# A change to a kernel

A Trainium2 kernel in raw Bass for eight cores. Each change is traced through the code before it is run; then its result is given, and at the end why.

## The inputs

From the reference program:

~~~python
D_MODEL = 1024
BATCH = 32
SEQ = 256
DEPTH = 1
DEC_BATCH = 4
DEC_SEQ = 2048
PAST_LEN = 512
GRID_W = 64
N_HEADS = 8
HEAD_DIM = 64
D_ATT = N_HEADS * HEAD_DIM
N_POOL_GROUPS = 4
POOL_WINDOWS = (2, 4, 8, 16)
D_POOL = 512
POOL_GROUP_DIM = D_POOL // N_POOL_GROUPS
N_BRANCHES = 2
D_IN = D_POOL + 3 * D_ATT + N_BRANCHES * D_MODEL
D_FF = 2816
NA_KH = 8
NA_KW = 16
Q_BLOCK = 128
N_MOD = 9
EPS = 1e-6
NEG = -1e30
kernel_name = "hybrid_pool_natten_macaron_step"
def setup_inputs(seed: int = 0) -> dict:
    key = jax.random.key(seed)
    ks = jax.random.split(key, 32)
    f32 = jnp.float32
    def nrm(k, shape, scale=1.0):
        return jax.random.normal(k, shape, f32) * scale
    def gain(k, shape):
        return 1.0 + 0.1 * jax.random.normal(k, shape, f32)
    D = D_MODEL
    return {
        "x_prompt": nrm(ks[0], (BATCH, SEQ, D)),
        "x_sample": nrm(ks[1], (DEC_BATCH, DEC_SEQ, D)),
        "cache_k": nrm(ks[2], (DEC_BATCH, DEPTH, PAST_LEN, N_HEADS, HEAD_DIM)),
        "cache_v": nrm(ks[3], (DEC_BATCH, DEPTH, PAST_LEN, N_HEADS, HEAD_DIM)),
        "c": nrm(ks[4], (DEC_BATCH, D)),
        "c_ctx": nrm(ks[5], (D,)),
        "w_ada": nrm(ks[6], (DEPTH, D, N_MOD * D), D ** -0.5),
        "b_ada": nrm(ks[7], (DEPTH, N_MOD * D), 0.02),
        "g_ff1": gain(ks[8], (DEPTH, D)),
        "w_ff1_in": nrm(ks[9], (DEPTH, D, 2 * D_FF), D ** -0.5),
        "w_ff1_out": nrm(ks[10], (DEPTH, D_FF, D), D_FF ** -0.5),
        "g_mix": gain(ks[11], (DEPTH, D)),
        "w_in": nrm(ks[12], (DEPTH, D, D_IN), D ** -0.5),
        "q_gain": gain(ks[13], (DEPTH, HEAD_DIM)),
        "k_gain": gain(ks[14], (DEPTH, HEAD_DIM)),
        "w_pool": nrm(ks[15], (DEPTH, N_POOL_GROUPS, POOL_GROUP_DIM, POOL_GROUP_DIM), POOL_GROUP_DIM ** -0.5),
        "pool_scale": gain(ks[16], (DEPTH, D_POOL)),
        "rpb": nrm(ks[17], (DEPTH, N_HEADS, 2 * NA_KH - 1, 2 * NA_KW - 1), 0.1),
        "w_br_pool": nrm(ks[18], (DEPTH, D_POOL, D), D_POOL ** -0.5),
        "w_br_att": nrm(ks[19], (DEPTH, D_ATT, D), D_ATT ** -0.5),
        "w_out": nrm(ks[20], (DEPTH, D, D), D ** -0.5),
        "g_ff2": gain(ks[21], (DEPTH, D)),
        "w_ff2_in": nrm(ks[22], (DEPTH, D, 2 * D_FF), D ** -0.5),
        "w_ff2_out": nrm(ks[23], (DEPTH, D_FF, D), D_FF ** -0.5),
    }
~~~

## The kernel

This version passes the check below. Parts that the changes do not touch are left out, as marked.

~~~python
import contextlib
import numpy as np
import concourse.bass as bass
import concourse.mybir as mybir
from concourse.bass_utils import run_bass_kernel_spmd
F32 = mybir.dt.float32
BF16 = mybir.dt.bfloat16
AF = mybir.ActivationFunctionType
ALU = mybir.AluOpType
D = 1024
DFF = 2816
NJ = DFF // 128
NBLK = NJ // 2
# ... lines 14 to 17 left out
NOWN = NTOK_P + NTOK_S
# ... lines 19 to 26 left out
TT_ALL = [(0, 512, 0), (512, 512, 0), (1024, 512, 1), (1536, 512, 1), (2048, 256, 1)]
# ... lines 28 to 52 left out
def weight_units():
    units = []
    units += [("ada", u) for u in range(36)]
    for which in range(2):
# ... lines 57 to 60 left out
    units += [("wo", u) for u in range(4)]
# ... lines 62 to 65 left out
class Ring:
    def __init__(self, banks):
        self.banks = banks
        self.i = 0
    def next(self):
        b = self.banks[self.i % len(self.banks)]
        self.i += 1
        return b
class Norm:
    def __init__(self, i, stage, tile, sq, sc, mo, bufs=2):
        self.i = i
        self.stage = stage
        self.tile = tile
        self.sq = [sq[c % len(sq)] for c in range(8)]
        self.sc = [sc[c % len(sc)] for c in range(8)]
        self.mo = [mo[c % len(mo)] for c in range(8)]
# ... lines 82 to 88 stand in the diff
    alive = True
    for cost in main:
        m += cost
        while alive and s * total_main < m * total_side:
            try:
                s += next(side)
            except StopIteration:
                alive = False
    for _ in side:
        pass
def weave_gen(main, total_main, side, total_side):
    m = s = 0.0
    alive = True
    for cost in main:
        m += cost
        yield cost
        while alive and s * total_main < m * total_side:
            try:
                c = next(side)
            except StopIteration:
                alive = False
                break
            s += c
            yield c
    for c in side:
        yield c
def chain(*gens):
    for g in gens:
        for c in g:
            yield c
def run_all(gen):
    for _ in gen:
        pass
class Order:
# ... lines 123 to 126 left out
        self.bank = {}
# ... lines 128 to 134 left out
    def put(self, *step, bank=None):
        assert step not in self.nth, step
        self.nth[step] = self.kinds.get(step[0], 0)
        self.kinds[step[0]] = self.nth[step] + 1
        if bank is not None:
            self.bank[step] = bank
        self.steps.append(step)
    def after(self, *step):
        return self.nth[step] + 1
    def total(self, kind):
        return self.kinds[kind]
    def weight_sequence(self):
# ... lines 147 to 158 left out
        def wo(half):
# ... lines 160 to 173 left out
        for nm in ("q", "k", "p", "v"):
            win(0, nm)
        for nm in ("q", "k", "v"):
# ... lines 177 to 199 left out
    def give_back(self, *tag):
        self.free.append(self.slot[self.wpos[tag]])
        self.load()
def norm_order(o, nm, stat_banks, gap=0):
    i = nm.i
    for c in range(8):
        o.put("sq", i, c)
        yield 1
    for _ in range(gap):
        yield 1
    o.put("stat", i, bank=stat_banks.next())
    for _ in range(gap - 1):
        yield 1
    o.put("rstd", i)
    yield 1
    for c in range(8):
        o.put("sc", i, c)
        if gap:
            yield 1
            if c:
                o.put("mod", i, c - 1)
        else:
            o.put("mod", i, c)
            yield 1
# ... lines 224 to 229 stand in the diff
        o.give_back("ada", u)
def ff_order(o, which, tiles, rings, side):
    def pump(k):
        while k > 0 and side:
            try:
                next(side[0][1])
                k -= 1
            except StopIteration:
                side.pop(0)
    ntt = len(tiles)
    items = [(b, step) for b in range(NBLK) for step in range(ntt)]
    prev = None
    for cur in items + [None]:
        b, step = cur if cur else (NBLK, 0)
        first, last = which == 0 and b == 0, b >= NBLK - 1
        while side and side[0][0] <= step and not last:
# ... lines 246 to 249 left out
        def gate_up(jj):
# ... lines 251 to 253 left out
            o.put(*gu, bank=(rings["A"].next(), rings["A"].next()))
            if riders:
                o.put(*o.rider[gu], bank=rings["DN"].next())
                if jj == 1:
                    o.give_back("ada", riders[jj][0])
        if cur:
            gate_up(0)
            pump(3)
            if first and step + 1 < ntt:
                run_all(norm_order(o, NORMS[step + 1], rings["B"]))
            if first and step == 1:
                bank = rings["C"].next()
                ada_order(o, range(8, 12), bank)
                o.put("adaev", 8, 4, bank=bank)
                o.put("der", 2)
        for m in range(8):
# ... lines 270 to 272 left out
            if prev:
                o.put("dn", which, prev[0], tiles[prev[1]], m, bank=rings["DN"].next())
                if which == 1 and prev[0] == NBLK - 1:
                    o.put("out", tiles[prev[1]], m)
# ... lines 277 to 279 left out
            o.give_back("ffu", which, b)
        if prev and which == 0 and prev[0] == NBLK - 1:
# ... lines 282 to 288 stand in the diff
                o.put("mixconst")
            if which == 0 and prev[0] == 9:
                for i in range(3, 9):
                    o.put("der", i)
        prev = cur
    return side
def qk_order(o, half, nm, dense, stat):
    tiles = HALF_TILES[half] + ((4,) if half == 1 and nm == "k" else ())
    late = []
    for t in tiles:
        for hp in range(4):
            o.put("qk", half, nm, t, hp, bank=dense.next())
            late.append((half, nm, t, hp))
            if len(late) > 1:
                o.put("qkn", *late.pop(0), bank=stat.next())
            yield 2.0 * TT_ALL[t][1] / 512
    for u in range(2):
        o.give_back("win", half, nm, u)
    for x in late:
        o.put("qkn", *x, bank=stat.next())
def v_order(o, half, dense):
    o.put("vones", half)
    for i in range(NKV[half] // 128):
        o.put("v", half, i, bank=dense.next())
        yield 1.75
    for u in range(2):
        o.give_back("win", half, "v", u)
def pool_mix_order(o, half, g, dense):
    for ti in range(2):
        o.put("pmix", half, g, ti, bank=dense.next())
def p_order(o, half, dense, keep):
    late = []
    for g in range(4):
        if half == 0 and g == 0:
            o.put("ppad")
        if half == 1:
            o.put("phalo", g, bank=dense.next())
            yield 0.5
        for ti in range(2):
            o.put("p", half, g, ti, bank=dense.next())
            yield 1.75
        if g % 2 == 1:
            o.give_back("win", half, "p", g // 2)
        o.put("psum", half, g, 0)
        yield 0.25
        for x in late:
            pool_mix_order(o, half, x, dense)
        late = []
        for lvl in range(1, g + 1):
            o.put("psum", half, g, lvl)
            yield 0.25
        o.put("pedge", half, g)
        yield 0.25
        o.put("pdiff", half, g)
        yield 0.25
        if not keep:
            late.append(g)
    yield 0.25
    yield 0.25
    for x in late:
        pool_mix_order(o, half, x, dense)
# ... lines 350 to 396 left out
def merge_order(o, half, dense, jps):
    for jp in jps:
        for bb in range(2):
            for ti in range(2):
                for x in range(2):
                    o.put("gate", half, 2 * jp + bb, ti, x, bank=dense.next())
                    yield 1.75
                    o.put("br", half, 2 * jp + bb, ti, x, bank=dense.next())
                    yield 0.9
        for tag in ("g0", "br", "g1"):
            o.give_back(tag, half, jp)
def wo_order(o, half, dense):
    for ti in range(2):
        for m in range(8):
            o.put("wo", half, ti, m, bank=dense.next())
            yield 1.75
    for mu in range(4):
        o.give_back("wo", half, mu)
def make_order():
    o = Order()
    rings = {"A": Ring([0, 1, 2, 3]), "B": Ring([4, 5]), "C": Ring([6, 7]), "DN": Ring([4, 5, 6, 7])}
    o.put("xload", 0)
    o.load()
    for c in range(8):
        o.put("sq", 0, c)
    bank = rings["C"].next()
    ada_order(o, range(0, 4), bank)
    o.put("stat", 0, bank=rings["B"].next())
    ada_order(o, range(4, 8), bank)
    for t in (1, 2, 3, 4):
        o.put("xload", t)
    o.put("rstd", 0)
    for c in range(8):
        o.put("sc", 0, c)
    o.put("adaev", 0, 8, bank=bank)
    o.put("der", 0)
    o.put("der", 1)
# ... lines 434 to 444 stand in the diff
          ctx_order(o), 32.0)
    d3 = Ring([6, 7])
    weave(weave_gen(merge_order(o, 0, d3, range(4)), 64.0, p_order(o, 1, d3, True), 23.0), 108.0,
# ... lines 448 to 450 left out
    d4 = Ring([0, 1, 2, 3, 6, 7])
    for g in range(4):
        pool_mix_order(o, 1, g, d4)
    run_all(merge_order(o, 1, d4, [0]))
    run_all(wo_order(o, 0, d4))
    o.put("xreload", 2)
    o.put("xreload", 3)
    weave(merge_order(o, 1, d4, [1, 2, 3]), 64.0,
          chain(norm_order(o, NORMS[10], rings["B"], gap=4), norm_order(o, NORMS[11], rings["B"], gap=4)), 52.0)
    wg = wo_order(o, 1, d4)
    for _ in range(8):
        next(wg)
    weave(wg, 14.0, norm_order(o, NORMS[12], rings["B"], gap=4), 20.0)
    left = ff_order(o, 1, (0, 1, 2, 3), rings, [(3, norm_order(o, NORMS[13], rings["B"], gap=4))])
    assert not left and o.loaded == len(o.wseq)
# ... lines 466 to 470 left out
    def wait_ge(self, sem, value):
        if value > self.passed.get(sem.name, 0):
            self.passed[sem.name] = value
            self.e.wait_ge(sem, value)
# ... lines 475 to 493 left out
def build_program():
# ... lines 495 to 512 left out
    yo = dout("yoT", [128, 8, NOWN])
# ... lines 514 to 517 left out
    after, total, BANK = o.after, o.total, o.bank
    with es:
# ... lines 520 to 523 left out
        sig = {name: sem(name) for name in SIGNALS}
        ld_x = [sem("ld_x%d" % i) for i in range(10)]
        ld_w = [sem("ld_w%d" % i) for i in range(NSLOT)]
        spilled = [sem("spilled%d" % i) for i in range(4)]
# ... lines 528 to 531 left out
        def mem(off, nbytes, dtype, pattern=None, **dims):
            assert off % 4 == 0 and nbytes % 4 == 0 and off + nbytes <= NARENA * 4
            v = arena_t[:, off // 4:(off + nbytes) // 4]
            if dtype == BF16:
                v = v.bitcast(BF16)
            if pattern is not None:
                v = v.rearrange(pattern, **dims)
            return v
# ... lines 540 to 544 left out
        XT = [take(16384, F32, "p (c t) -> p c t", c=8) for _ in range(4)]
# ... lines 546 to 551 left out
        DER = take(576, F32, "p (i c k) -> p i c k", i=9, c=8)
# ... lines 553 to 566 left out
        oX = [0, 16384, 32768, 49152]
        oS = top[0]
        oYT = oS + 8192
        oRS = oYT + 8192
        oTB = oRS + 4096
        oF = oTB + 4096
        oXH = oF + 8192
        oG = oXH + 8256
        XH = mem(oXH, 8192, F32, "p (c t) -> p c t", c=8)
        RS = mem(oRS, 4096, F32, "p (s t) -> p s t", s=2)
# ... lines 577 to 591 stand in the diff
        KNF = mem(oG + 8192, 8192, F32, "p (s t) -> p s t", s=4)
        VST = mem(oG + 16384, 8192, F32, "p (s t) -> p s t", s=4)
        PRC = mem(oG + 24576, 4096, BF16, "p (s h t) -> p s h t", s=2, h=2)
        PRW = mem(oG, 10240, BF16, "p (s h t) -> p s h t", s=2, h=2)
# ... lines 596 to 625 stand in the diff
            if st[0] == "sq":
                name = "sq_" + NORMS[st[1]].sq[st[2]]
                SQ_AT[st[1:]] = (sig[name], cnt.add(name))
            elif st[0] == "sc":
                name = "sc_" + NORMS[st[1]].sc[st[2]]
                SC_AT[st[1:]] = (sig[name], cnt.add(name))
            elif st[0] == "mod":
                name = "xn_" + NORMS[st[1]].mo[st[2]]
                MOD_AT[st[1:]] = (sig[name], cnt.add(name))
            elif st[0] in ("psum", "pedge"):
                PS_AT[st] = cnt.add("ps")
            elif st[0] == "adaev":
# ... lines 638 to 640 left out
            elif st[0] == "adap":
# ... lines 642 to 648 left out
        def norm_of(stage, t):
            return 5 * stage + t
        def normed(q, i):
            for c in range(8):
                q.wait_ge(*MOD_AT[i, c])
# ... lines 654 to 661 left out
        def unit_done(tag):
# ... lines 663 to 670 left out
                return sig["dn"], after("dn", tag[1], tag[2], last_tile(tag[1]), 7)
# ... lines 672 to 683 left out
            return sig["wom"], after("wo", tag[1], 1, 2 * tag[2] + 1)
# ... lines 685 to 694 left out
        for n in range(16):
            sq, hp = ctx_at(n)
            ATT_AT[0, hp, sq // 2] = (sig["cat"], after("cturn", n))
# ... lines 698 to 700 left out
        def tile_ready(q, i, c):
            stage, t = NORMS[i].stage, NORMS[i].tile
            if stage == 0:
                q.wait_ge(ld_x[2 * t + c // 4], 16)
            elif stage == 1:
                q.wait_ge(sig["up"], after("gu", 0, NBLK - 1, t, 1))
                q.wait_ge(sig["y"], after("dn", 0, NBLK - 1, t, c))
            else:
# ... lines 709 to 717 stand in the diff
        @block.tensor
        def tensor_program(e):
            q = Queue(e)
# ... lines 721 to 725 left out
            def dense(b, w, cs, t, i, done, rider=None):
                n = TT_ALL[t][1]
                for kc in range(8):
                    q.wait_ge(*MOD_AT[i, kc])
                    mm = e.matmul(bank_ap(b)[:, 0:n], lhsT=w[:, kc, cs], rhs=xnview(kc, t),
                                  start=kc == 0, stop=kc == 7)
                    if rider:
                        _kind, u, bb = rider
                        if kc == 0:
                            take_bank(BANK[rider], sig["mod"], ADA_AT[u, bb])
                            unit_landed(q, ("ada", u))
                        am = e.matmul(bank_ap(BANK[rider])[:, 0:2],
# ... lines 738 to 742 left out
            def ada(u):
                group, units = next((g, n) for g, n in ADA_GROUPS if g <= u < g + n)
                b = BANK["ada", u]
                if u == group:
                    take_bank(b, sig["mod"], ADA_AT[u, 1])
# ... lines 748 to 756 left out
            def stat(i):
# ... lines 758 to 765 left out
                mm.then_inc(sig["stat"], 1)
# ... lines 767 to 777 left out
            def dn(which, b, t, m):
# ... lines 779 to 787 left out
                mm.then_inc(sig["dn"], 1)
# ... lines 789 to 803 left out
            def v(half, i):
# ... lines 805 to 810 left out
                for kc in range(8):
                    tag = ("win", half, "v", kc // 4)
                    unit_landed(q, tag)
                    q.wait_ge(*MOD_AT[norm_of(1, tk // 512), kc])
# ... lines 815 to 817 left out
            def phalo(g):
# ... lines 819 to 823 left out
                for kc in range(8):
                    q.wait_ge(*MOD_AT[norm_of(1, 4), kc])
# ... lines 826 to 844 left out
            def cs(n):
                sq, hp = ctx_at(n)
                for h in range(2):
                    take_bank(h, sig["cexp"], n + 1)
                q.wait_ge(sig["qn"], after("qkn", 0, "q", sq // 2, hp))
                q.wait_ge(sig["kcast"], 4 * (sq // 2) + hp + 1)
# ... lines 851 to 858 left out
            def cpv(n):
                sq, hp = ctx_at(n)
# ... lines 861 to 863 left out
                q.wait_ge(sig["vb"], after("v", 0, 2 * sq + 1))
# ... lines 865 to 938 left out
            def br(half, j, ti, x):
# ... lines 940 to 944 left out
                for kc in range(4):
# ... lines 946 to 949 left out
                    mm = e.matmul(bank_ap(b), lhsT=unit_view(tag)[:, 4 * x + kc, j % 2 * 128:j % 2 * 128 + 128],
                                  rhs=src[:, kc, ti * 512:(ti + 1) * 512], start=kc == 0, stop=kc == 3)
                mm.then_inc(sig["br"], 1)
            def wo(half, ti, m):
                b = BANK["wo", half, ti, m]
                take_bank(b, sig["wo"], after("wo", half, ti, m))
                tag = ("wo", half, m // 2)
                unit_landed(q, tag)
                for j in range(8):
                    q.wait_ge(sig["mrg"], merge_turn(half, j, ti) + 1)
                    mm = e.matmul(bank_ap(b), lhsT=unit_view(tag)[:, j, m % 2 * 128:m % 2 * 128 + 128],
                                  rhs=MRG[half][j][:, ti * 512:(ti + 1) * 512], start=j == 0, stop=j == 7)
                mm.then_inc(sig["wom"], 1)
            do = dict(ada=ada, stat=stat, gu=gu, dn=dn, qk=qk, qkn=qkn, v=v, phalo=phalo, p=p, pmix=pmix, cs=cs,
                      cpv=cpv, cturn=cturn, ls=ls, lpv=lpv, lturn=lturn, gate=gate, br=br, wo=wo)
# ... lines 965 to 968 left out
        def scalar_program(e):
# ... lines 970 to 972 left out
            def sq(i, c):
                if NORMS[i].sq[c] != "a":
# ... lines 975 to 981 stand in the diff
                if i >= 2:
                    for c in range(8):
                        q.wait_ge(*SC_AT[i - 2, c])
                q.wait_ge(sig["consts"], 2)
                q.wait_ge(sig["stat"], i + 1)
                e.activation(out=r, in_=bank_ap(BANK["stat", i])[:, 0:n], func=AF.Ln, bias=EPSC,
                             scale=1.0).then_inc(sig["ln"], 1)
                q.wait_ge(sig["ln"], i + 1)
                e.activation(out=r, in_=r, func=AF.Exp, scale=-0.5).then_inc(sig["rstd"], 1)
            def mod(i, c):
                nm = NORMS[i]
                if nm.mo[c] != "a":
                    return
# ... lines 995 to 1001 stand in the diff
                n = TT_ALL[t][1]
                k = after("gu", which, b, t, jj)
# ... lines 1004 to 1007 left out
                e.activation(out=SIL[:, (k - 1) % 2, 0:n], in_=bank_ap(BANK["gu", which, b, t, jj][0])[:, 0:n],
                             func=AF.Silu).then_inc(sig["sil"], 1)
            def qk(half, nm, t, hp):
                n = TT_ALL[t][1]
# ... lines 1012 to 1014 left out
                e.activation(out=SQ[:, (k - 1) % 2, 0:n], in_=bank_ap(BANK["qk", half, nm, t, hp])[:, 0:n],
                             func=AF.Square).then_inc(sig["qsq"], 1)
            def qkn(half, nm, t, hp):
                n = TT_ALL[t][1]
# ... lines 1019 to 1022 left out
                e.activation(out=r, in_=bank_ap(BANK["qkn", half, nm, t, hp])[:, 0:n], func=AF.Ln, bias=EPSC,
# ... lines 1024 to 1026 left out
            def v(half, i):
# ... lines 1028 to 1032 left out
                e.activation(out=VST[:, i % 4, :], in_=bank_ap(BANK["v", 0, i]), func=AF.Copy).then_inc(sig["vst"], 1)
            def pmix(half, g, ti):
# ... lines 1035 to 1038 left out
                e.activation(out=YT[:, g, ti * 512:(ti + 1) * 512], in_=bank_ap(BANK["pmix", half, g, ti]),
                             func=AF.Identity, scale=PSC[:, g:g + 1]).then_inc(sig["yt"], 1)
# ... lines 1041 to 1054 left out
            def lexp(n, g):
# ... lines 1056 to 1061 left out
                elif n >= 2:
# ... lines 1063 to 1067 left out
            def gate(half, j, ti, x):
# ... lines 1069 to 1073 left out
                e.activation(out=SG[:, turn % 2 * 2 + x, :], in_=bank_ap(BANK["gate", half, j, ti, x]), func=AF.Tanh,
                             scale=0.5).then_inc(sig["tanh"], 1)
            do = dict(sq=sq, rstd=rstd, mod=mod, gu=gu, qk=qk, qkn=qkn, v=v, pmix=pmix, cexp=cexp, ebexp=ebexp,
# ... lines 1077 to 1081 left out
        def vector_program(e):
# ... lines 1083 to 1089 left out
            def sq(i, c):
                if NORMS[i].sq[c] != "v":
# ... lines 1092 to 1105 stand in the diff
                if nm.mo[c] != "v":
                    return
# ... lines 1108 to 1114 stand in the diff
            def adaev(group, units):
                b, b0, nb = BANK["adaev", group, units], 2 * group, 2 * units
                q.wait_ge(sig["ld_bada"], 16)
                q.wait_ge(sig["ada"], after("ada", group + units - 1))
                for k in range(2):
                    ev = e.tensor_tensor(out=MODT[:, b0:b0 + nb, k],
                                         in0=bank_ap(b)[:, 0:2 * nb].rearrange("p (b k) -> p b k", k=2)[:, :, k],
                                         in1=BADA[:, b0:b0 + nb], op=ALU.add)
                ev.then_inc(sig["mod"], 1)
            def adap(u, bb):
# ... lines 1125 to 1127 left out
                e.tensor_scalar(out=MODT[:, k, :], in0=bank_ap(BANK["adap", u, bb])[:, 0:2],
                                scalar1=BADA[:, k:k + 1], scalar2=None, op0=ALU.add).then_inc(sig["mod"], 1)
            def der(i):
                src = MODT[:, i * 8:(i + 1) * 8, :]
                q.wait_ge(sig["mod"], ADA_AT[4 * i + 3, 1])
                if i % 3 == 0:
                    d = e.tensor_copy(out=DER[:, i, :, :], in_=src)
                elif i % 3 == 1:
                    q.wait_ge(sig["ld_gn"], 16)
                    for k in range(2):
                        d = e.scalar_tensor_tensor(out=DER[:, i, :, k], in0=src[:, :, k], scalar=1.0,
                                                   in1=GN[:, i // 3, :], op0=ALU.add, op1=ALU.mult)
                else:
                    d = e.tensor_scalar(out=DER[:, i, :, :], in0=src, scalar1=0.5, scalar2=None, op0=ALU.mult)
                d.then_inc(sig["der"], 1)
            def gu(which, b, t, jj):
                n = TT_ALL[t][1]
                k = after("gu", which, b, t, jj)
                turn = HB_TURN[which, b, t]
                if turn >= 2:
                    w2, b2, t2 = HB_TILE[turn - 2]
                    q.wait_ge(sig["dn"], after("dn", w2, b2, t2, 7))
                q.wait_ge(sig["sil"], k)
                q.wait_ge(sig["up"], k)
                e.tensor_tensor(out=HB[:, turn % 2, jj, 0:n], in0=SIL[:, (k - 1) % 2, 0:n],
                                in1=bank_ap(BANK["gu", which, b, t, jj][1])[:, 0:n],
                                op=ALU.mult).then_inc(sig["hb"], 1)
            def dn(which, b, t, m):
# ... lines 1156 to 1163 stand in the diff
                e.tensor_scalar(out=QG, in0=GAINS[:, 0:1], scalar1=0.125, scalar2=None,
                                op0=ALU.mult).then_inc(sig["qg"], 1)
            def qkn(half, nm, t, hp):
                t0, n, _c = TT_ALL[t]
                k = after("qkn", half, nm, t, hp)
                tl0 = t0 - BASE[half]
                ps = bank_ap(BANK["qk", half, nm, t, hp])[:, 0:n]
# ... lines 1171 to 1181 stand in the diff
                                           op0=ALU.mult, op1=ALU.mult).then_inc(sig["qn"], 1)
                elif half == 1:
                    e.scalar_tensor_tensor(out=KT[1][:, hp, tl0:tl0 + n], in0=ps, scalar=KG, in1=rs,
                                           op0=ALU.mult, op1=ALU.mult).then_inc(sig["qn"], 1)
                else:
                    x = 4 * t + hp
                    q.wait_ge(st_nk[x % 4], 16 * (x // 4))
                    e.scalar_tensor_tensor(out=KNF[:, x % 4, 0:n], in0=ps, scalar=KG, in1=rs,
                                           op0=ALU.mult, op1=ALU.mult).then_inc(sig["qn"], 1)
# ... lines 1191 to 1197 stand in the diff
            def v(half, i):
                dst = VB[half][:, i, :, :].rearrange("p h (t d) -> p h t d", t=2)[:, :, :, 0:64]
                if half == 1:
                    src = bank_ap(BANK["v", 1, i])
                    q.wait_ge(sig["v"], after("v", 1, i))
                else:
                    src = VST[:, i % 4, :]
# ... lines 1205 to 1215 stand in the diff
                e.tensor_scalar(out=PP[1][:, 0, 1032:1040], in0=ab[:, 0:8], scalar1=FLG[:, 1:2], scalar2=None,
                                op0=ALU.mult)
                e.tensor_scalar(out=PP[1][:, 0, 0:8], in0=ab[:, 8:16], scalar1=FLG[:, 0:1], scalar2=None,
                                op0=ALU.mult).then_inc(sig["pph"], 1)
            def p(half, g, ti):
                ab = bank_ap(BANK["p", half, g, ti])
                q.wait_ge(sig["dt"], 4 * half + g)
                q.wait_ge(sig["p"], after("p", half, g, ti))
                if half == 1:
                    cp = e.tensor_copy(out=PP[1][:, 0, 8 + ti * 512:8 + (ti + 1) * 512], in_=ab)
                else:
                    cp = e.tensor_copy(out=PP[0][:, 2 * ti:2 * ti + 2, 8:264],
                                       in_=ab.rearrange("p (s l) -> p s l", s=2))
                cp.then_inc(sig["pp"], 1)
# ... lines 1230 to 1244 stand in the diff
                elif lvl == 2:
                    a = e.tensor_tensor(out=ta[:, :, 4:lp - 3], in0=tb[:, :, 2:lp - 5], in1=tb[:, :, 6:lp - 1],
                                        op=ALU.add)
                elif lvl == 3:
# ... lines 1249 to 1251 left out
            def pedge(half, g):
                wb, ls_ = (PSA, PSB)[g % 2][half], PLEN[half][1]
# ... lines 1254 to 1257 left out
                                op=ALU.mult).then_inc(sig["ps"], 1)
            def pdiff(half, g):
# ... lines 1260 to 1267 stand in the diff
                    q.wait_ge(sig["cpv"], 16)
                    q.wait_ge(sig["pm"], 8)
                q.wait_ge(sig["ps"], PS_AT["pedge", half, g])
                e.scalar_tensor_tensor(out=dt.rearrange("p (s l) -> p s l", s=ns), in0=wb[:, :, 8:ls_ + 8],
                                       scalar=1.0 / (2, 4, 8, 16)[g], in1=PP[half][:, :, 8:ls_ + 8],
# ... lines 1273 to 1280 stand in the diff
                q.wait_ge(sig["ct"], n - 1)
                q.wait_ge(sig["crc"], n + 1)
                for x in range(4):
                    d = e.tensor_scalar(out=ON[:, s, x * 64:(x + 1) * 64], in0=ab[:, x * 66:x * 66 + 64],
                                        scalar1=RC[:, s, x:x + 1], scalar2=None, op0=ALU.mult)
                d.then_inc(sig["con"], 1)
            def cturn(n):
                sq, hp = ctx_at(n)
                q.wait_ge(sig["ct"], n + 1)
                e.tensor_copy(out=QT[0][:, hp, sq * 256:(sq + 1) * 256],
                              in_=bank_ap(2 + n % 2)[:, 0:256]).then_inc(sig["cat"], 1)
# ... lines 1292 to 1299 left out
            def lnorm(n):
                s, ab = n % 2, bank_ap(4 + n % 2)
                q.wait_ge(sig["lpv"], after("lpv", n, 2))
                e.reciprocal(out=RC[:, s, 0:2], in_=ab[:, 0:132].rearrange("p (x e) -> p x e", e=66)[:, :, 64]
# ... lines 1304 to 1306 left out
                for x in range(2):
                    d = e.tensor_scalar(out=ON[:, s, x * 64:(x + 1) * 64], in0=ab[:, x * 66:x * 66 + 64],
                                        scalar1=RC[:, s, x:x + 1], scalar2=None, op0=ALU.mult)
                d.then_inc(sig["lon"], 1)
            def lturn(n):
                _e, hp, b = LATS[n]
                q.wait_ge(sig["lt"], n + 1)
                e.tensor_copy(out=QT[1][:, hp, b * 128:(b + 1) * 128],
                              in_=bank_ap(4 + n % 2)[:, 264:392]).then_inc(sig["lat"], 1)
            def br(half, j, ti, x):
# ... lines 1317 to 1322 left out
                e.scalar_tensor_tensor(out=sg, in0=sg, scalar=1.0, in1=bank_ap(BANK["br", half, j, ti, x]),
                                       op0=ALU.add, op1=ALU.mult).then_inc(sig["sgm"], 1)
                if x == 1:
# ... lines 1326 to 1331 left out
                    e.tensor_tensor(out=MRG[half][j][:, ti * 512:(ti + 1) * 512], in0=SG[:, s, :], in1=SG[:, s + 1, :],
                                    op=ALU.add).then_inc(sig["mrg"], 1)
            def wo(half, ti, m):
                t = HALF_TILES[half][ti]
                cond = TT_ALL[t][2]
# ... lines 1337 to 1344 stand in the diff
                      cturn=cturn, lbias=lbias, lnorm=lnorm, lturn=lturn, br=br, wo=wo)
            for kind, *at in o.steps:
# ... lines 1347 to 1349 left out
        def gpsimd_program(e):
# ... lines 1351 to 1356 left out
            def sq(i, c):
                if NORMS[i].sq[c] != "p":
# ... lines 1359 to 1382 stand in the diff
                if kind in do:
                    do[kind](*at)
        @block.sync
        def sync_program(e):
# ... lines 1387 to 1390 left out
            def xload(t):
                t0, n, _c = TT_ALL[t]
                if t:
                    u = (None, 6, 10, 13, 15)[t]
# ... lines 1395 to 1401 stand in the diff
                e.dma_start(out=CST, in_=cst_d[:, :]).then_inc(sig["ld_cst"], 16)
# ... lines 1403 to 1409 stand in the diff
                t0, n, _c = TT_ALL[t]
                x = 4 * t + hp
                q.wait_ge(sig["qn"], after("qkn", half, nm, t, hp))
                e.dma_start(out=nk_d[:, hp, t0:t0 + n], in_=KNF[:, x % 4, 0:n]).then_inc(st_nk[x % 4], 16)
# ... lines 1414 to 1418 left out
            def ebload(ent):
# ... lines 1420 to 1424 left out
                elif ent == 1:
# ... lines 1426 to 1431 left out
            def xreload(t):
                q.wait_ge(spilled[t], 16)
# ... lines 1434 to 1436 left out
                elif t == 1:
                    q.wait_ge(sig["lt"], NLAT)
                elif t == 2:
# ... lines 1440 to 1451 stand in the diff
                if kind in do:
                    do[kind](*at)
# ... lines 1454 to 1465 left out
def pack_weights(inp):
    f = lambda k: np.asarray(inp[k][0], np.float32)
    out = np.empty((len(UNITS), 128, SLOT_ELEMS), np.float32)
    ada, w_in, brp, bra, wo = f("w_ada"), f("w_in"), f("w_br_pool"), f("w_br_att"), f("w_out")
# ... lines 1470 to 1473 left out
    for i, u in enumerate(UNITS):
        if u[0] == "ada":
            v = cols(ada, u[1] * 256)
        elif u[0] == "ffg":
            v = cols(ffi[u[1]], u[2] * 128)
        elif u[0] == "ffu":
# ... lines 1480 to 1574 left out
def kernel(**inputs):
# ... lines 1576 to 1578 left out
    B, S = 32, 256
# ... lines 1580 to 1583 left out
    for i in range(NCORES):
        r = res.results[i]
        b, par = i // 2, i % 2
        yo = r["yoT"].transpose(2, 1, 0).reshape(NOWN, D)
# ... lines 1588 to 1592 left out
~~~

## The check

Each version is built for the chip and then run in the instruction-level simulator with its race detector on. The run must end, and the outputs must be finite and agree with the reference within bounds. A version can fail by a data race, a semaphore race, a deadlock, NaN or inf, wrong values, a read of memory that it has not written, or a refusal by the build. The simulator fills memory that was never written with NaN and refuses most reads of bytes that still belong to an earlier tile.

## Change 1, to the kernel above

~~~diff
--- before.py
+++ after.py
@@ -82,7 +82,7 @@
         self.bufs = bufs
 NORMS = [Norm(0, 0, 0, "va", "v", "av", bufs=8), Norm(1, 0, 1, "a", "v", "a")]
 NORMS += [Norm(t, 0, t, "pppppppa", "vvvp", "a") for t in (2, 3, 4)]
-NORMS += [Norm(5 + t, 1, t, "pa", "vvvp", "a") for t in range(5)]
+NORMS += [Norm(5 + t, 1, t, "p", "v", "a", bufs=0) for t in range(5)]
 NORMS += [Norm(10 + t, 2, t, "pa", "v" if t < 2 else "vvvp", "a") for t in range(4)]
 def weave(main, total_main, side, total_side):
     m = s = 0.0
@@ -224,6 +224,27 @@
     if gap:
         yield 1
         o.put("mod", i, 7)
+def mix_norm_order(o, nm, stat_banks):
+    i = nm.i
+    for c in range(8):
+        o.put("sq", i, c)
+        yield 1
+    for _ in range(5):
+        yield 1
+    o.put("stat", i, bank=stat_banks.next())
+    for _ in range(2):
+        yield 1
+    o.put("rstd", i)
+    for _ in range(3):
+        yield 1
+    for c in range(11):
+        if c < 8:
+            o.put("sc", i, c)
+            yield 1
+        if c >= 3:
+            o.put("mod", i, c - 3)
+            yield 1
+MIX_NORM_STEPS = 34
 def ada_order(o, us, bank):
     for u in us:
         o.put("ada", u, bank=bank)
@@ -282,7 +303,8 @@
             t = tiles[prev[1]]
             if t < 4:
                 o.put("spill", t)
-            side.append((prev[1], norm_order(o, NORMS[5 + t], rings["B"], gap=4)))
+            if t < 2:
+                side.append((prev[1], mix_norm_order(o, NORMS[5 + t], rings["B"])))
         if prev and prev[1] == ntt - 1:
             o.give_back("ffd", which, prev[0])
             if which == 0 and prev[0] == 0:
@@ -434,11 +456,13 @@
     for c in range(8):
         o.put("mod", 0, c)
     left = ff_order(o, 0, (0, 1, 2, 3, 4), rings, [])
-    while left and left[0][0] <= 2:
-        run_all(left.pop(0)[1])
-    d1, s1 = Ring([0, 1, 2, 3, 4, 5]), Ring([6, 7])
-    weave(qk_order(o, 0, "q", d1, s1), 16.0, chain(*[g for _t, g in left]), 40.0)
-    weave(chain(qk_order(o, 0, "k", d1, s1), v_order(o, 0, d1)), 30.0, p_order(o, 0, d1, False), 21.0)
+    for _t, g in left:
+        run_all(g)
+    d1, s1, n1 = Ring([0, 1, 2, 3, 4]), Ring([6, 7]), Ring([5])
+    products = weave_gen(chain(qk_order(o, 0, "q", d1, s1), qk_order(o, 0, "k", d1, s1)), 32.0,
+                         chain(v_order(o, 0, d1), p_order(o, 0, d1, False)), 35.0)
+    weave(products, 67.0, chain(*[mix_norm_order(o, NORMS[5 + t], n1) for t in (2, 3, 4)]),
+          3.0 * MIX_NORM_STEPS)
     o.put("kvc")
     d2, s2 = Ring([4, 5, 6]), Ring([7])
     weave(chain(qk_order(o, 1, "q", d2, s2), qk_order(o, 1, "k", d2, s2), v_order(o, 1, d2)), 54.0,
@@ -577,15 +601,15 @@
         TB = {2: mem(oTB, 4096, F32, "p (s t) -> p s t", s=2), 8: mem(oG, 16384, F32, "p (s t) -> p s t", s=8)}
         HB = mem(oF, 4096, BF16, "p (s j t) -> p s j t", s=2, j=2)
         SIL = mem(oF + 4096, 4096, F32, "p (s t) -> p s t", s=2)
-        QT = (mem(oX[2], 8192, BF16, "p (h t) -> p h t", h=4), mem(oS, 8192, BF16, "p (h t) -> p h t", h=4))
-        KT = (mem(oX[2] + 8192, 8192, BF16, "p (h t) -> p h t", h=4),
-              mem(oX[0], 10240, BF16, "p (h t) -> p h t", h=4))
-        VB = (mem(oX[3], 8448, BF16, "p (i h f) -> p i h f", i=8, h=4),
-              mem(oX[1], 10560, BF16, "p (i h f) -> p i h f", i=10, h=4))
-        KCT = mem(oX[1] + 11616, 4096, BF16, "p (h t) -> p h t", h=4)
-        VC = mem(oX[0] + 10240, 4224, BF16, "p (i h f) -> p i h f", i=4, h=4)
-        RC = mem(oX[1] + 10560, 32, F32, "p (s c) -> p s c", s=2)
-        ON = mem(oX[1] + 10592, 1024, BF16, "p (s t) -> p s t", s=2)
+        QT = (mem(oX[0], 8192, BF16, "p (h t) -> p h t", h=4), mem(oS, 8192, BF16, "p (h t) -> p h t", h=4))
+        KT = (mem(oX[0] + 8192, 8192, BF16, "p (h t) -> p h t", h=4),
+              mem(oX[2], 10240, BF16, "p (h t) -> p h t", h=4))
+        VB = (mem(oX[1], 8448, BF16, "p (i h f) -> p i h f", i=8, h=4),
+              mem(oX[3], 10560, BF16, "p (i h f) -> p i h f", i=10, h=4))
+        KCT = mem(oX[3] + 11616, 4096, BF16, "p (h t) -> p h t", h=4)
+        VC = mem(oX[2] + 10240, 4224, BF16, "p (i h f) -> p i h f", i=4, h=4)
+        RC = mem(oX[3] + 10560, 32, F32, "p (s c) -> p s c", s=2)
+        ON = mem(oX[3] + 10592, 1024, BF16, "p (s t) -> p s t", s=2)
         YT = mem(oYT, 8192, BF16, "p (g t) -> p g t", g=4)
         SQ = mem(oG, 2048, BF16, "p (s t) -> p s t", s=2)
         RSQ = mem(oG + 2048, 6144, F32, "p (s t) -> p s t", s=3)
@@ -596,30 +620,36 @@
         EBS = [mem(oG + 10240 + 6144 * s, 6144, F32) for s in range(2)]
         EBX = [mem(oG + 22528 + 3072 * s, 3072, BF16) for s in range(2)]
         SG = mem(oF, 8192, F32, "p (s t) -> p s t", s=4)
-        MRG = ([mem(oX[2] + 8192 + 2048 * j, 2048, BF16) for j in range(4)]
-               + [mem(oX[3] + 2048 * j, 2048, BF16) for j in range(4)],
+        MRG = ([mem(oX[0] + 8192 + 2048 * j, 2048, BF16) for j in range(4)]
+               + [mem(oX[1] + 2048 * j, 2048, BF16) for j in range(4)],
                [mem(oG + 2048 * j, 2048, BF16) for j in range(8)])
         PLEN = ((4, 256), (1, 1024))
         PP, PSA, PSB, DT = [], [], [], []
         for half, (ns, ls) in enumerate(PLEN):
             nb = ns * (ls + 16) * 4
-            o_b = oF if half == 0 else oX[3] + 8192
-            o_dt = ([oX[3] + 8448, oX[3] + 10496] if half == 0
+            o_p, o_a, o_b = (oS, oTB, oTB + nb) if half == 0 else (oXH, oRS, oX[1] + 8192)
+            o_dt = ([oX[1] + 8448, oX[1] + 10496] if half == 0
                     else [oXH + nb, oXH + nb + 2048, o_b + nb, oRS + nb])
-            PP.append(mem(oXH, nb, F32, "p (s l) -> p s l", s=ns))
-            PSA.append(mem(oRS, nb, F32, "p (s l) -> p s l", s=ns))
+            PP.append(mem(o_p, nb, F32, "p (s l) -> p s l", s=ns))
+            PSA.append(mem(o_a, nb, F32, "p (s l) -> p s l", s=ns))
             PSB.append(mem(o_b, nb, F32, "p (s l) -> p s l", s=ns))
             DT.append([mem(x, 2048, BF16) for x in o_dt])
         def bank_ap(b):
             return psum_t[:, b * 512:(b + 1) * 512]
         def pair_ap(b, n):
             return psum_t[:, b * 512:(b + 2) * 512].rearrange("p (h n) -> p h n", h=2)[:, :, 0:n]
-        def xview(c, t):
-            n = TT_ALL[t][1]
-            return XT[t][:, c, :] if t < 4 else XH[:, c, 0:n]
+        def xtile(t, stage):
+            return XH if t == 4 else XT[(t + 2) % 4 if stage == 2 else t]
+        def xview(c, t, stage):
+            return xtile(t, stage)[:, c, 0:TT_ALL[t][1]]
         def xnview(c, t):
             t0, n, _c = TT_ALL[t]
             return XN[:, c, t0:t0 + n]
+        def scaled(i, c):
+            nm = NORMS[i]
+            if nm.bufs == 0:
+                return xview(c, nm.tile, nm.stage)
+            return TB[nm.bufs][:, c % nm.bufs, 0:TT_ALL[nm.tile][1]]
         SQ_AT, SC_AT, MOD_AT, PS_AT, ADA_AT = {}, {}, {}, {}, {}
         cnt = Count()
         for st in o.steps:
@@ -709,9 +739,11 @@
                 q.wait_ge(sig["mg"], after("gate", t // 2, 7, t % 2, 1))
                 q.wait_ge(sig["wo"], after("wo", t // 2, t % 2, c))
         def scale_ready(q, i, c):
-            if NORMS[i].bufs == 2 and c >= 2:
+            if NORMS[i].bufs == 0 and NORMS[i].tile < 4:
+                q.wait_ge(spilled[NORMS[i].tile], 16)
+            elif NORMS[i].bufs == 2 and c >= 2:
                 q.wait_ge(*MOD_AT[i, c - 2])
-            elif NORMS[i].bufs == 2 and i >= 2:
+            elif NORMS[i].bufs == 2 and NORMS[i - 1].bufs == 2:
                 q.wait_ge(*MOD_AT[i - 1, c + 6])
             q.wait_ge(sig["rstd"], i + 1)
         block = es.enter_context(nc.Block())
@@ -975,7 +1007,7 @@
                     return
                 t = NORMS[i].tile
                 tile_ready(q, i, c)
-                e.activation(out=xnview(c, t), in_=xview(c, t), func=AF.Square).then_inc(sig["sq_a"], 1)
+                e.activation(out=xnview(c, t), in_=xview(c, t, NORMS[i].stage), func=AF.Square).then_inc(sig["sq_a"], 1)
             def rstd(i):
                 n = TT_ALL[NORMS[i].tile][1]
                 r = RS[:, i % 2, 0:n]
@@ -995,7 +1027,7 @@
                 _t0, n, cond = TT_ALL[nm.tile]
                 q.wait_ge(sig["der"], after("der", 3 * nm.stage + 1))
                 q.wait_ge(*SC_AT[i, c])
-                e.activation(out=xnview(c, nm.tile), in_=TB[nm.bufs][:, c % nm.bufs, 0:n], func=AF.Identity,
+                e.activation(out=xnview(c, nm.tile), in_=scaled(i, c), func=AF.Identity,
                              bias=DER[:, 3 * nm.stage, c, cond:cond + 1],
                              scale=DER[:, 3 * nm.stage + 1, c, cond:cond + 1]).then_inc(sig["xn_a"], 1)
             def gu(which, b, t, jj):
@@ -1092,14 +1124,14 @@
                     return
                 t = NORMS[i].tile
                 tile_ready(q, i, c)
-                e.tensor_tensor(out=xnview(c, t), in0=xview(c, t), in1=xview(c, t),
+                e.tensor_tensor(out=xnview(c, t), in0=xview(c, t, NORMS[i].stage), in1=xview(c, t, NORMS[i].stage),
                                 op=ALU.mult).then_inc(sig["sq_v"], 1)
             def sc(i, c):
                 if NORMS[i].sc[c] != "v":
                     return
                 n = TT_ALL[NORMS[i].tile][1]
                 scale_ready(q, i, c)
-                e.tensor_tensor(out=TB[NORMS[i].bufs][:, c % NORMS[i].bufs, 0:n], in0=xview(c, NORMS[i].tile),
+                e.tensor_tensor(out=scaled(i, c), in0=xview(c, NORMS[i].tile, NORMS[i].stage),
                                 in1=RS[:, i % 2, 0:n], op=ALU.mult).then_inc(sig["sc_v"], 1)
             def mod(i, c):
                 nm = NORMS[i]
@@ -1108,7 +1140,7 @@
                 _t0, n, cond = TT_ALL[nm.tile]
                 q.wait_ge(sig["der"], after("der", 3 * nm.stage + 1))
                 q.wait_ge(*SC_AT[i, c])
-                e.tensor_scalar(out=xnview(c, nm.tile), in0=TB[nm.bufs][:, c % nm.bufs, 0:n],
+                e.tensor_scalar(out=xnview(c, nm.tile), in0=scaled(i, c),
                                 scalar1=DER[:, 3 * nm.stage + 1, c, cond:cond + 1],
                                 scalar2=DER[:, 3 * nm.stage, c, cond:cond + 1],
                                 op0=ALU.mult, op1=ALU.add).then_inc(sig["xn_v"], 1)
@@ -1156,8 +1188,8 @@
                 _t0, n, cond = TT_ALL[t]
                 q.wait_ge(sig["der"], after("der", 6 * which + 2))
                 q.wait_ge(sig["dn"], after("dn", which, b, t, m))
-                e.scalar_tensor_tensor(out=xview(m, t), in0=bank_ap(BANK["dn", which, b, t, m])[:, 0:n],
-                                       scalar=DER[:, 6 * which + 2, m, cond:cond + 1], in1=xview(m, t),
+                e.scalar_tensor_tensor(out=xview(m, t, 2 * which), in0=bank_ap(BANK["dn", which, b, t, m])[:, 0:n],
+                                       scalar=DER[:, 6 * which + 2, m, cond:cond + 1], in1=xview(m, t, 2 * which),
                                        op0=ALU.mult, op1=ALU.add).then_inc(sig["y"], 1)
             def mixconst():
                 q.wait_ge(sig["ld_gains"], 16)
@@ -1171,11 +1203,13 @@
                 rs = RSQ[:, (k - 1) % 3, 0:n]
                 q.wait_ge(sig["qg"], 1)
                 if half == 0:
+                    q.wait_ge(spilled[0], 16)
+                    normed(q, norm_of(1, 0))
+                elif nm == "k":
                     q.wait_ge(spilled[2], 16)
                     normed(q, norm_of(1, 2))
-                elif nm == "k":
-                    q.wait_ge(spilled[0], 16)
-                    normed(q, norm_of(1, 0))
+                else:
+                    q.wait_ge(sig["dt"], 4)
                 q.wait_ge(sig["qrs"], k)
                 if nm == "q":
                     e.scalar_tensor_tensor(out=QT[half][:, hp, tl0:tl0 + n], in0=ps, scalar=QG, in1=rs,
@@ -1191,7 +1225,7 @@
                     q.wait_ge(sig["qn"], k)
                     e.tensor_copy(out=KT[0][:, hp, tl0:tl0 + n], in_=KNF[:, x % 4, 0:n]).then_inc(sig["kcast"], 1)
             def vones(half):
-                t = 3 if half == 0 else 1
+                t = 1 if half == 0 else 3
                 q.wait_ge(spilled[t], 16)
                 normed(q, norm_of(1, t))
                 e.memset(VB[half].rearrange("p i h (t e) -> p (i h t) e", t=2)[:, :, 64:66], 1.0)
@@ -1205,11 +1239,11 @@
                     q.wait_ge(sig["vst"], i + 1)
                 e.tensor_copy(out=dst, in_=src.rearrange("p (h t d) -> p h t d", h=4, t=2)).then_inc(sig["vb"], 1)
             def ppad():
-                normed(q, norm_of(1, 4))
                 e.memset(PP[0][:, :, 0:8], 0.0)
                 e.memset(PP[0][:, :, 264:272], 0.0).then_inc(sig["pph"], 1)
             def phalo(g):
                 ab = bank_ap(BANK["phalo", g])
+                normed(q, norm_of(1, 4))
                 q.wait_ge(sig["ld_cst"], 16)
                 q.wait_ge(sig["dt"], 4 + g)
                 q.wait_ge(sig["ph"], g + 1)
@@ -1230,15 +1264,17 @@
             def psum(half, g, lvl):
                 pp, ta, tb, lp = PP[half], PSA[half], PSB[half], PLEN[half][1] + 16
                 if lvl == 0:
+                    if half == 0:
+                        q.wait_ge(sig["dn"], after("dn", 0, NBLK - 1, 4, 7))
+                    else:
+                        normed(q, norm_of(1, 4))
                     q.wait_ge(sig["pph"], 2 + g if half else 1)
                     q.wait_ge(sig["pp"], after("p", half, g, 1))
                     a = e.tensor_tensor(out=ta[:, :, 1:lp], in0=pp[:, :, 0:lp - 1], in1=pp[:, :, 1:lp], op=ALU.add)
                 else:
                     q.wait_ge(sig["ps"], PS_AT["psum", half, g, lvl - 1])
                 if lvl == 1:
-                    if half == 0:
-                        q.wait_ge(sig["dn"], after("dn", 0, NBLK - 1, 4, 7))
-                    else:
+                    if half == 1:
                         q.wait_ge(sig["cpv"], 16)
                         q.wait_ge(sig["pm"], 8)
                     a = e.tensor_tensor(out=tb[:, :, 2:lp - 1], in0=ta[:, :, 1:lp - 2], in1=ta[:, :, 3:lp], op=ALU.add)
@@ -1260,8 +1296,8 @@
                 wb, (ns, ls_) = (PSA, PSB)[g % 2][half], PLEN[half]
                 dt = DT[half][g % len(DT[half])]
                 if half == 0:
-                    q.wait_ge(spilled[3], 16)
-                    normed(q, norm_of(1, 3))
+                    q.wait_ge(spilled[1], 16)
+                    normed(q, norm_of(1, 1))
                     if g >= 2:
                         q.wait_ge(sig["pm"], after("pmix", 0, g - 2, 1))
                 else:
@@ -1273,8 +1309,8 @@
                                        op0=ALU.mult, op1=ALU.subtract).then_inc(sig["dt"], 1)
             def cpv(n):
                 s, ab = n % 2, bank_ap(2 + n % 2)
-                q.wait_ge(spilled[1], 16)
-                normed(q, norm_of(1, 1))
+                q.wait_ge(spilled[3], 16)
+                normed(q, norm_of(1, 3))
                 q.wait_ge(sig["cpv"], n + 1)
                 e.reciprocal(out=RC[:, s, 0:4], in_=ab[:, 0:264].rearrange("p (x e) -> p x e", e=66)[:, :, 64]
                              ).then_inc(sig["crc"], 1)
@@ -1337,8 +1373,8 @@
                 q.wait_ge(sig["der"], after("der", 5))
                 q.wait_ge(reloaded[t], 16)
                 q.wait_ge(sig["wom"], after("wo", half, ti, m))
-                e.scalar_tensor_tensor(out=xview(m, t), in0=bank_ap(BANK["wo", half, ti, m]),
-                                       scalar=DER[:, 5, m, cond:cond + 1], in1=xview(m, t),
+                e.scalar_tensor_tensor(out=xview(m, t, 2), in0=bank_ap(BANK["wo", half, ti, m]),
+                                       scalar=DER[:, 5, m, cond:cond + 1], in1=xview(m, t, 2),
                                        op0=ALU.mult, op1=ALU.add).then_inc(sig["wo"], 1)
             do = dict(sq=sq, sc=sc, mod=mod, adaev=adaev, adap=adap, der=der, gu=gu, dn=dn, mixconst=mixconst, qkn=qkn,
                       vones=vones, v=v, ppad=ppad, phalo=phalo, p=p, psum=psum, pedge=pedge, pdiff=pdiff, cpv=cpv,
@@ -1359,24 +1395,24 @@
                     return
                 t = NORMS[i].tile
                 tile_ready(q, i, c)
-                e.tensor_tensor(out=xnview(c, t), in0=xview(c, t), in1=xview(c, t),
+                e.tensor_tensor(out=xnview(c, t), in0=xview(c, t, NORMS[i].stage), in1=xview(c, t, NORMS[i].stage),
                                 op=ALU.mult).then_inc(sig["sq_p"], 1)
             def sc(i, c):
                 if NORMS[i].sc[c] != "p":
                     return
                 n = TT_ALL[NORMS[i].tile][1]
                 scale_ready(q, i, c)
-                e.tensor_tensor(out=TB[NORMS[i].bufs][:, c % NORMS[i].bufs, 0:n], in0=xview(c, NORMS[i].tile),
+                e.tensor_tensor(out=scaled(i, c), in0=xview(c, NORMS[i].tile, NORMS[i].stage),
                                 in1=RS[:, i % 2, 0:n], op=ALU.mult).then_inc(sig["sc_p"], 1)
             def mixconst():
                 e.dma_start(out=WPOOL, in_=w_pool.rearrange("g c d -> c g d")).then_inc(sig["ld_wpool"], 16)
                 e.dma_start(out=IDENT, in_=id_d[:, :]).then_inc(sig["ld_ident"], 16)
             def kvc():
-                q.wait_ge(spilled[0], 16)
-                normed(q, norm_of(1, 0))
+                q.wait_ge(spilled[2], 16)
+                normed(q, norm_of(1, 2))
                 e.dma_start(out=VC.rearrange("p i h f -> p (i h f)"), in_=cv_d[:, :]).then_inc(sig["ld_vc"], 16)
-                q.wait_ge(spilled[1], 16)
-                normed(q, norm_of(1, 1))
+                q.wait_ge(spilled[3], 16)
+                normed(q, norm_of(1, 3))
                 e.dma_start(out=KCT, in_=ck_d[:, :, :]).then_inc(sig["ld_kct"], 16)
             do = dict(wload=wload, sq=sq, sc=sc, mixconst=mixconst, kvc=kvc)
             for kind, *at in o.steps:
@@ -1395,7 +1431,7 @@
                     q.wait_ge(ld_w[o.slot[u]], 16 * o.landed(u))
                 src = xin[:, 8 * t0:8 * (t0 + n)].rearrange("p (c t) -> p c t", c=8)
                 for h in range(2):
-                    e.dma_start(out=(XT[t] if t < 4 else XH)[:, 4 * h:4 * h + 4, :],
+                    e.dma_start(out=xtile(t, 0)[:, 4 * h:4 * h + 4, :],
                                 in_=src[:, 4 * h:4 * h + 4, :]).then_inc(ld_x[2 * t + h], 16)
             def mixconst():
                 e.dma_start(out=GAINS, in_=gainT[:, :]).then_inc(sig["ld_gains"], 16)
@@ -1403,7 +1439,7 @@
             def spill(t):
                 q.wait_ge(sig["y"], after("dn", 0, NBLK - 1, t, 7))
                 e.dma_start(out=xs_d[:, t * 4096:(t + 1) * 4096],
-                            in_=XT[t].rearrange("p c t -> p (c t)")).then_inc(spilled[t], 16)
+                            in_=xtile(t, 0).rearrange("p c t -> p (c t)")).then_inc(spilled[t], 16)
             def qkn(half, nm, t, hp):
                 if half == 1 or nm == "q":
                     return
@@ -1440,12 +1476,12 @@
                     q.wait_ge(sig["wom"], after("wo", 0, 1, 7))
                 else:
                     q.wait_ge(sig["pm"], total("pmix"))
-                e.dma_start(out=XT[t].rearrange("p c t -> p (c t)"),
+                e.dma_start(out=xtile(t, 2).rearrange("p c t -> p (c t)"),
                             in_=xs_d[:, t * 4096:(t + 1) * 4096]).then_inc(reloaded[t], 16)
             def out(t, m):
                 t0, n, _c = TT_ALL[t]
                 q.wait_ge(sig["y"], after("dn", 1, NBLK - 1, t, m))
-                e.dma_start(out=yo[:, m, t0:t0 + n], in_=xview(m, t)).then_inc(sig["out"], 16)
+                e.dma_start(out=yo[:, m, t0:t0 + n], in_=xview(m, t, 2)).then_inc(sig["out"], 16)
             do = dict(xload=xload, mixconst=mixconst, spill=spill, qkn=qkn, v=v, ebload=ebload, xreload=xreload,
                       out=out)
             for kind, *at in o.steps:
~~~

### Trace

1. Hunks in order.
- NORMS 5..9: all squares on "p", all scales on "v", bufs=0.
- `mix_norm_order`, with `MIX_NORM_STEPS = 34`.
- ff_order queues side norms only for t<2.
- make_order: d1 loses bank 5, n1 = Ring([5]), v and p run beside q and k, norms 7..9 are woven in.
- Buffers: XT[0] and XT[2] swap roles, as do XT[1] and XT[3]; PP[0], PSA[0], PSB[0] move.
- `xtile`, `xview` gain a stage; `scaled` gives an in-place target.
- `scale_ready` waits for the spill.
- sq, sc, mod, dn, wo, xload, spill, xreload and out use the new views.
- Waits altered in qkn, vones, ppad, phalo, psum, pdiff, cpv and kvc.

2. Step count. Eight squares, 5 gaps, 2, 3, then 11 trips giving 8 scale yields and 8 mod yields: 8+5+2+3+16 = 34, as the constant says. Trip c=0 puts sc 0; c=3 puts sc 3 and mod 0; c=10 puts mod 7. Every mod follows its sc, and all eight of each are put once.

3. In-place scale. Does `out=scaled(i, c)` destroy x before it is saved? For i=5, tile 0, vector waits `spilled[0] >= 16`, and spill(0) waits the last y of tile 0, so DRAM has the value first. gpsimd also reads XT[0] in sq. The scale waits `sig["rstd"] >= 6`; rstd waits stat 6, and stat must consume all eight squares. The lines of stat are left out, but their squares come from `SQ_AT`, whose keys and semaphores follow `NORMS[st[1]].sq`. Input and output APs are identical, so no partial overlap arises. Tile 4 has no spill and its x is never reloaded; XH may be consumed.

4. mod. Scalar reads `scaled(i, c)` after `SC_AT[i, c]`, on sc_v. Those increments come from vector alone, in step order, so the counter has one meaning. TB[0] is never indexed, since bufs==0 returns early.

5. `NORMS[i - 1].bufs == 2`. For i=1, NORMS[0].bufs is 8: no wait, as before. For i=2,3,4 the wait on the earlier norm's mod stays. For i=10, NORMS[9] has 0, so mod 9 is not waited; norm 9 does not touch TB. The last TB[2] user before is norm 4, whose mods feed the tile-4 gu.

6. Regions of half 0's pool. nb = 4*272*4 = 4352. PP[0] is oS..oS+4352. PSA[0] is oTB..oTB+4352, reaching oF+256. PSB[0] is oF+256..oF+4608, over HB and 512 bytes of SIL. RS at oRS is free of them, which matters because norms 7..9 still use it. Are HB, SIL and TB dead? psum level 0 now waits `after("dn", 0, NBLK - 1, 4, 7)`, the last dn of the first feed-forward; dn consumes HB, which vector made from SIL, which scalar wrote, and TB was drained before gu. The wait precedes the first write to `ta`, so it covers the level-1 write too. That closes it.

7. PP[0] at oS: ppad drops all waits. Among the printed views only QT[1] occupies oS, and it comes later. Its q write waits `sig["dt"] >= 4`, that is pdiff(0,3), the last reader of PP[0]; pedge and psum precede it through ps. Closed at the `else` of qkn.

8. Half 0 targets. QT[0] and KT[0] in XT[0]: qkn waits spilled[0] and norm 5. VB[0] in XT[1]: vones waits spilled[1] and norm 6. DT[0] at oX[1]+8448 clears VB's 8448 bytes and waits the same pair. Norms 5 and 6 are run out before `products`, so none of these waits points at a later step.

9. Half 1 targets. KT[1], VC in XT[2]: waits on spilled[2], norm 7. VB[1], KCT, RC, ON in XT[3]: spilled[3], norm 8. Norms 7..9 finish in the products weave, before kvc. KCT ends at 11616+4096 = 15712, inside 16384. PSB[1] at oX[1]+8192 overlaps VB[0]'s tail and DT[0]; `cpv >= 16` and `pm >= 8` still stand at level 1.

10. XH and RS for half 1. phalo waits norm 9's mods before writing PP[1]; psum level 0 waits them before PSA[1] writes oRS. Norm 9's mods follow its scales, and norm 8's scales precede on the same counter, so both RS slots are read out.

11. Stage 2 views. `XT[(t + 2) % 4]`: tiles 2, 3 go to XT[0], XT[1]; tiles 0, 1 to XT[2], XT[3]. xreload(2) waits `wom` for wo(0,1,7), which frees MRG[0] in both XT[0] and XT[1]; xreload(3) follows on the same queue and adds `pm` total. xreload(1) into XT[3] waits lt. The first branch is left out. The swap is uniform, and wo, dn with 2*which, sq, sc and out all pass stage 2.

12. PSUM. n1 uses bank 5, d1 uses 0..4, s1 uses 6,7: disjoint. Norms 7, 8, 9 share bank 5 in turn; the take in stat is left out. The earlier users were the feed-forward rings. The Trainium skill makes same-bank access by two engines at the same time an error, but here, in the order between a stat and its `rstd`, PE writes banks other than bank 5, which that `rstd` reads.

13. RS slots: rstd(7) waits all scales of norm 5, rstd(8) of norm 6, rstd(9) of norm 7; all earlier in the order.

14. Weights. The sequence is q, k, p, v for half 0, yet v now starts after the first qk step. Does v land before q is given back? All eight units must be resident at once: q, k, p, v, two each. NSLOT and `load` are left out. Feed-forward units are all returned by then. A unit is 4096 bytes (8*256 bf16). The early xload(4), needing unit 15 after only eight returned ada units, hints at eight slots or so, not proof. With fewer than eight, PE would wait on v before finishing q, a deadlock. The printed lines do not show it.

15. Deadlock otherwise: each engine follows one total order. The new waits (spill, dt 4, norms, dn) all name earlier steps; gpsimd's wload and sq obey the same list. Operands: gpsimd squares stay in SBUF; vector's PSUM reads keep one PSUM input.

16. Weighing. No conflict was found. The riskiest new access is vector's in-place scale over XT, closed by `q.wait_ge(spilled[NORMS[i].tile], 16)`; the relocated PP[0] is closed by `dt >= 4`. The remaining doubt is slot count for the early v units. A pass is forecast.

Verdict before the run: it passes the check (chance of passing: 77 in 100).

### Result

The version passed the check. It also gave the right result on a Trainium2 chip.

## Why change 1 passed

A near version deadlocked:

~~~text
DeadlockException: Deadlock detected!
simulate(): machine quiescent with 5 timeline(s) still parked — deadlock:
  Core 0: ACT waits for PE, PE waits for ACT.
  Core 0: ACT is stuck at I-11300 (EventSemaphore, just before kernel.py:1047): s_qk (Sem132) is 2 and must be >= 3. PE I-4271 (Matmult, kernel.py:762) would add 1, but comes 9 instructions after I-4262, where PE is stuck; 33 more instructions would add to it.
  Core 0: PE is stuck at I-4262 (EventSemaphore, just before kernel.py:762): s_ln (Sem116) is 7 and must be >= 8. ACT I-11307 (Activation, kernel.py:1019) would add 1, but comes 7 instructions after I-11300, where ACT is stuck; 6 more instructions would add to it.
[cut]
~~~

From that version to this one:

~~~diff
--- before.py
+++ after.py
@@ -459,8 +459,8 @@
     for _t, g in left:
         run_all(g)
-    d1, s1 = Ring([0, 1, 2, 3, 4, 5]), Ring([6, 7])
+    d1, s1, n1 = Ring([0, 1, 2, 3, 4]), Ring([6, 7]), Ring([5])
     products = weave_gen(chain(qk_order(o, 0, "q", d1, s1), qk_order(o, 0, "k", d1, s1)), 32.0,
                          chain(v_order(o, 0, d1), p_order(o, 0, d1, False)), 35.0)
-    weave(products, 67.0, chain(*[mix_norm_order(o, NORMS[5 + t], rings["B"]) for t in (2, 3, 4)]),
+    weave(products, 67.0, chain(*[mix_norm_order(o, NORMS[5 + t], n1) for t in (2, 3, 4)]),
           3.0 * MIX_NORM_STEPS)
     o.put("kvc")
~~~

The easiest place to break was the statistics bank. A stat matmul fills it and `rstd` empties it, adding to `sig["ln"]`, with other steps between. PE and ACT each follow the one order. `d1, s1, n1 = Ring([0, 1, 2, 3, 4]), Ring([6, 7]), Ring([5])` keeps bank 5 from every dense product of this weave, so within it only a later stat waits for that bank, after the earlier `rstd`.

The near version drew stats from `rings["B"]`, banks 4 and 5, both also in `d1`. Its weave puts q product 1 in bank 0, v 0 and 1 in banks 1 and 2, q product 2 in bank 3 and v 2 in bank 4. Then stat 7 is placed, in bank 5, as PE's wait for `s_ln` before product 3 shows, then q product 3 in bank 5, and only then rstd 7. PE waits for `s_ln` to reach 8, which is rstd 7. ACT, at the Square of product 3, waits for `s_qk` to reach 3 and cannot reach that `Ln`.

The rule comes from code and message: a bank's next user must not precede, in the shared order, the step that releases it, if the releasing engine must read that user's result first.

The trace in hindsight. The forecast was right. Step 12 came nearest to the reason by finding the rings disjoint, but it tested bank conflict only, not the ordering cycle that the separate bank prevents; step 15's claim that new waits name earlier steps covers spills, norms, dn and dt, not bank waits. Steps 3, 11, 12 and 14 leaned on left-out lines: stat's body, the first reload branch, the bank take and the slot count. The result settles step 14: the early v units cause no deadlock.

To carry over. When a software-pipelined order puts steps between filling a PSUM bank and the step that releases it, check that no ring hands that bank to a product placed in the gap, since in-order engines can then wait on each other.
